# A change to a kernel

A Trainium2 kernel in raw Bass. Each change is traced through the code before it is run; then its result is given, and at the end why.

## The inputs

From the reference program:

~~~python
D_MODEL = 2048
BATCH = 1
SEQ = 256
DEPTH = 1
D_MIX = D_MODEL
POOL_WIDTH = D_MIX // 4
POOL_WINDOWS = (2, 4, 8, 16)
POOL_GROUPS = len(POOL_WINDOWS)
POOL_GROUP_DIM = POOL_WIDTH // POOL_GROUPS
CONV_WIDTH = D_MIX // 4
CONV_HEADS = 4
CONV_K = 3
NSA_WIDTH = D_MIX - POOL_WIDTH - CONV_WIDTH
HEAD_DIM = 128
NSA_HEADS = NSA_WIDTH // HEAD_DIM
NSA_KV_HEADS = 2
NSA_GROUP = NSA_HEADS // NSA_KV_HEADS
KV_DIM = NSA_KV_HEADS * HEAD_DIM
N_BRANCH = 3
CMP_LEN = 32
CMP_STRIDE = 16
CMP_HIDDEN = 256
SEL_LEN = 64
N_SELECT = 16
SEL_FORCE = 1.0e4
WINDOW = 512
WIN_Q_BLOCK = 128
SEL_Q_BLOCK = 32
D_IN = POOL_WIDTH + 3 * CONV_WIDTH + NSA_WIDTH + 6 * KV_DIM + N_BRANCH * NSA_HEADS
N_GROUPS_MOE = 4
EXPERTS_PER_GROUP = 8
N_EXPERTS = N_GROUPS_MOE * EXPERTS_PER_GROUP
D_EXPERT = 256
TOP_K_EXPERTS = 2
EPS = 1e-6
NEG = -1e30
kernel_name = 'hybrid_pool_conv_nsa_hmoe'
_drawn_inputs = setup_inputs
def setup_inputs(seed: int = 0) -> dict:
    key = jax.random.key(seed)
    ks = jax.random.split(key, 24)
    L = DEPTH
    def nrm(k, shape, fan_in):
        return jax.random.normal(k, shape, jnp.float32) * (fan_in ** -0.5)
    def gain(k, shape):
        return 1.0 + 0.05 * jax.random.normal(k, shape, jnp.float32)
    return {
        'x': jax.random.normal(ks[0], (BATCH, SEQ, D_MODEL), jnp.float32),
        'norm1_w': gain(ks[1], (L, D_MODEL)),
        'w_in': nrm(ks[2], (L, D_MODEL, D_IN), D_MODEL),
        'pool_w': nrm(ks[3], (L, POOL_GROUPS, POOL_GROUP_DIM, POOL_GROUP_DIM), POOL_GROUP_DIM),
        'pool_scale': gain(ks[4], (L, POOL_WIDTH)),
        'conv_w': nrm(ks[5], (L, CONV_K, CONV_WIDTH), CONV_K),
        'cmp_pe_k': 0.02 * jax.random.normal(ks[6], (L, CMP_LEN, HEAD_DIM), jnp.float32),
        'cmp_w1_k': nrm(ks[7], (L, CMP_LEN, HEAD_DIM, CMP_HIDDEN), CMP_LEN * HEAD_DIM),
        'cmp_w2_k': nrm(ks[8], (L, CMP_HIDDEN, HEAD_DIM), CMP_HIDDEN),
        'cmp_pe_v': 0.02 * jax.random.normal(ks[9], (L, CMP_LEN, HEAD_DIM), jnp.float32),
        'cmp_w1_v': nrm(ks[10], (L, CMP_LEN, HEAD_DIM, CMP_HIDDEN), CMP_LEN * HEAD_DIM),
        'cmp_w2_v': nrm(ks[11], (L, CMP_HIDDEN, HEAD_DIM), CMP_HIDDEN),
        'q_norm_w': gain(ks[12], (L, HEAD_DIM)),
        'k_norm_w': gain(ks[13], (L, N_BRANCH, HEAD_DIM)),
        'w_out': nrm(ks[14], (L, D_MIX, D_MODEL), D_MIX),
        'norm2_w': gain(ks[15], (L, D_MODEL)),
        'router_grp_w': nrm(ks[16], (L, D_MODEL, N_GROUPS_MOE), D_MODEL),
        'router_grp_b': 0.01 * jax.random.normal(ks[17], (L, N_GROUPS_MOE), jnp.float32),
        'router_exp_w': nrm(ks[18], (L, D_MODEL, N_EXPERTS), D_MODEL),
        'router_exp_b': 0.01 * jax.random.normal(ks[19], (L, N_EXPERTS), jnp.float32),
        'exp_w_gate': nrm(ks[20], (L, N_EXPERTS, D_MODEL, D_EXPERT), D_MODEL),
        'exp_w_up': nrm(ks[21], (L, N_EXPERTS, D_MODEL, D_EXPERT), D_MODEL),
        'exp_w_down': nrm(ks[22], (L, N_EXPERTS, D_EXPERT, D_MODEL), D_EXPERT),
    }
def setup_inputs(seed=0):
    import zlib
    import numpy as np
    out = dict(_drawn_inputs(seed))
    spreads = {}
    factors = {'cmp_pe_k': 7.327,
     'cmp_pe_v': 8.0,
     'q_norm_w': 4.905,
     'k_norm_w': 5.041,
     'router_grp_b': 8.0,
     'router_exp_b': 8.0}
    for name, (base, spread) in spreads.items():
        noise = np.random.default_rng([zlib.crc32(name.encode()), seed]).standard_normal(out[name].shape)
        drawn = base * np.exp(spread * noise) if base else spread * noise
        out[name] = __import__('jax').numpy.asarray(drawn.astype(out[name].dtype))
    for name, factor in factors.items():
        out[name] = (out[name] * factor).astype(out[name].dtype)
    return out
~~~

## The kernel

This version passes the check below. Parts that the changes do not touch are left out, as marked.

~~~python
from contextlib import ExitStack
import numpy as np
import concourse.bass as bass
from concourse import mybir
F32 = mybir.dt.float32
F32R = mybir.dt.float32r
I32 = mybir.dt.int32
ACT = mybir.ActivationFunctionType
ALU = mybir.AluOpType
AX = mybir.AxisListType.X
P = 128
S = 256
TT = S // P
D = 2048
KC = D // P
HD = 128
NH, NKV = 8, 2
G4 = NH // NKV
WINDOWS = (2, 4, 8, 16)
CMP_LEN, CMP_STRIDE = 32, 16
NC_ = (S - CMP_LEN) // CMP_STRIDE + 1
CH = 256
NGRP, EPG = 4, 8
NEXP = NGRP * EPG
F = 256
EPS = 1e-6
# ... lines 27 to 31 left out
NGATE = 3 * NH
TILE = 2048
RAW, SPL = 6, 3
N_IN, N_CMP, N_OUT = 36, 8, 16
T_CMP = N_IN
T_OUT = T_CMP + N_CMP
T_MOE = T_OUT + N_OUT
PER_GRP = 6 * EPG
LEAD = SPL
R_PE, R_CONV, R_PSC, R_QN, R_KN, N_ROWS = 0, 64, 76, 80, 81, 84
N_ROWLOADS = 6
N_SMALL = 10
def layer_kernel(nc, x, norm1_w, w_in, pool_w, pool_scale, conv_w, cmp_pe_k, cmp_w1_k, cmp_w2_k,
# ... lines 45 to 47 left out
    with ctx:
        def sem(name):
            return ctx.enter_context(nc.semaphore(name))
        def keep(name, shape, dt=F32):
            return ctx.enter_context(nc.sbuf_tensor(name, shape, dt))
        raw = keep("raw", [P, RAW, TILE])
        w_hi = keep("w_hi", [P, SPL, TILE], F32R)
        w_lo = keep("w_lo", [P, SPL, TILE], F32R)
        x1 = keep("x1", [P, TT, D])
        ident = keep("ident", [P, P])
        causal = keep("causal", [P, P])
        cmask = keep("cmask", [P, 2, TT, NC_])
        upper = keep("upper", [P, P])
        ones = keep("ones", [P, P])
        iota = keep("iota", [P, P])
        zero_r = keep("zero_r", [P, P], F32R)
        edge = keep("edge", [P, 4, 16])
        rows = keep("rows", [N_ROWS, P])
        cols = keep("cols", [P, N_ROWS])
        w2 = keep("w2", [P, 2, 2, HD])
        gates = keep("gates", [P, TT, NGATE])
        rbias = keep("rbias", [P, NGRP + NEXP])
        st = keep("st", [P, 64])
# ... lines 71 to 84 left out
        ((xT_hi, xT_lo), (blk_hi, blk_lo, prob, pT_sb), (_, x1T, junk), (hn, xg_hi, xg_lo)) = region(
            32768,
            [("xT_hi", [P, KC, S], F32R), ("xT_lo", [P, KC, S], F32R)],
            [("blk_hi", [P, 2, CMP_LEN, 2 * NC_], F32R), ("blk_lo", [P, 2, CMP_LEN, 2 * NC_], F32R),
             ("prob", [P, 2, G4, S], F32), ("pT_sb", [P, 2, TT, G4 * P], F32)],
# ... lines 90 to 102 stand in the diff
        )
        ((qT,), (norm2b,), (sel, selT, hgate, hval, hT_hi, hT_lo)) = region(
            8192,
            [("qT", [P, NH, S], F32)],
# ... lines 107 to 110 left out
        ((kT, vnat, znat, cT, poolw, hs, hsT, vc, kcn, kcT, smx), (rt, rw36)) = region(
            23040,
            [("kT", [P, 2, NKV, S], F32), ("vnat", [P, TT, 2, NKV * HD], F32),
             ("znat", [P, TT, 512], F32), ("cT", [P, 4, S], F32),
             ("poolw", [P, 4, P], F32), ("hs", [2 * NC_, 2, CH], F32), ("hsT", [P, 4, 2 * NC_], F32),
             ("vc", [NC_, NKV, HD], F32), ("kcn", [2 * NC_, HD], F32), ("kcT", [P, 2 * NC_], F32),
# ... lines 117 to 120 left out
        ps = ctx.enter_context(nc.psum_tensor("ps", [P, 8, 512], F32))
        raw_in = [sem(f"raw_in{i}") for i in range(RAW)]
        hi_ready, lo_ready, tile_used = sem("hi_ready"), sem("lo_ready"), sem("tile_used")
        x_in = [sem(f"x_in{t}") for t in range(TT)]
        norm1_in, rows_in, small_in, norm2_in = sem("norm1_in"), sem("rows_in"), sem("small_in"), sem("norm2_in")
        ident_ready, masks_ready = sem("ident_ready"), sem("masks_ready")
        pool_step, dve_step, act_step = sem("pool_step"), sem("dve_step"), sem("act_step")
        xsq_ready, xms_ready, xrt_ready, xrstd_ready = sem("xsq_ready"), sem("xms_ready"), sem("xrt_ready"), sem("xrstd_ready")
        xpose_done, xhi_ready, xlo_ready = sem("xpose_done"), sem("xhi_ready"), sem("xlo_ready")
        cols_done, cols_ready = sem("cols_done"), sem("cols_ready")
        znat_ready, post_done, zT_used = sem("znat_ready"), sem("post_done"), sem("zT_used")
        sq_ready, ms_ready, rt_ready = sem("sq_ready"), sem("ms_ready"), sem("rt_ready")
        v_kept, cT_ready, pT_ready, kvcT_ready = sem("v_kept"), sem("cT_ready"), sem("pT_ready"), sem("kvcT_ready")
# ... lines 134 to 146 stand in the diff
        logit_done, lexp_in, lexp_ready = sem("logit_done"), sem("lexp_in"), sem("lexp_ready")
        onehot_ready, rank_done, rank_kept = sem("onehot_ready"), sem("rank_done"), sem("rank_kept")
        cmb_ready, routed = sem("cmb_ready"), sem("routed")
        grp_cols, sel_ready, selT_done, selT_ready = sem("grp_cols"), sem("sel_ready"), sem("selT_done"), sem("selT_ready")
        share_done, share_ready = sem("share_done"), sem("share_ready")
        gather_done, xghi_ready, xglo_ready = sem("gather_done"), sem("xghi_ready"), sem("xglo_ready")
        silu_ready, h_ready, hT_done = sem("silu_ready"), sem("h_ready"), sem("hT_done")
# ... lines 154 to 156 left out
        col = lambda k: cols[:, k:k + 1]
        def over(ap, dim, shape):
            return ap.unsqueeze(dim).to_broadcast(shape)
        def tile_views(t, kind):
            if kind == "rows":
                return t.rearrange("p (c n) -> p c n", c=4)
            if kind == "gu":
                return t.rearrange("p (w c n) -> p w c n", w=2, c=4)
            return t.rearrange("p (f n) -> p f n", f=2)
        w_in_v = w_in.rearrange("(p c) n -> p c n", c=KC)
        w1_v = [w.rearrange("l d e -> d l e") for w in (cmp_w1_k, cmp_w1_v)]
        w_out_v = w_out.rearrange("(c p) n -> p c n", p=P)
        gate_v = exp_w_gate.rearrange("e (p c) n -> e p c n", c=KC)
# ... lines 170 to 175 stand in the diff
            return n0 + (4 if isinstance(e, int) and e == 0 else 6 * e + 2)
        block = ctx.enter_context(nc.Block())
        @block.sync
        def _(sp):
            def slot_free(n):
                sp.wait_ge(lo_ready, n - RAW + 1)
            sp.dma_start(norm1c[:, :], norm1_w.rearrange("(p c) -> p c", c=KC)).then_inc(norm1_in, 16)
# ... lines 183 to 188 left out
            for n in range(T_MOE):
# ... lines 190 to 202 left out
                if n < T_CMP:
                    b, q = divmod(n, 4)
                    src = w_in_v[:, 4 * q:4 * q + 4, BLOCK_COL[b]:BLOCK_COL[b] + 512]
                elif n < T_OUT:
# ... lines 207 to 220 stand in the diff
                sp.dma_start(dst[:, 0], gate_v[e, :, 4 * c:4 * c + 4, :]).then_inc(raw_in[slot], 16)
                sp.dma_start(dst[:, 1], up_v[e, :, 4 * c:4 * c + 4, :]).then_inc(raw_in[slot], 16)
            def load_down(e, n, slot, half):
                slot_free(n)
                dst = tile_views(raw[:, slot, :], "down")
                for f in range(2):
                    sp.dma_start(dst[:, f, :], down_v[e, :, f, 1024 * half:1024 * half + 1024]).then_inc(raw_in[slot], 16)
# ... lines 228 to 250 left out
        def _(pool):
            steps = [0]
            def step(ins):
                steps[0] += 1
                ins.then_inc(pool_step, 1)
                pool.wait_ge(pool_step, steps[0])
            step(pool.memset(ident[:, :], 0.0))
            step(pool.affine_select(out=ident[:, :], in_=ident[:, :], compare_op=ALU.not_equal, fill=1.0,
# ... lines 259 to 264 stand in the diff
                                    base=0, pattern=[[-1, P]], channel_multiplier=1))
            step(pool.affine_select(out=upper[:, :], in_=ones[:, :], compare_op=ALU.is_ge, fill=0.0,
                                    base=-1, pattern=[[1, P]], channel_multiplier=-1))
            for k, fill in ((0, NEG), (1, 0.0)):
                step(pool.memset(cmask[:, k, :, :], float(k)))
                step(pool.affine_select(out=cmask[:, k, :, :], in_=cmask[:, k, :, :], compare_op=ALU.is_ge,
                                        fill=fill, base=1 - CMP_LEN, pattern=[[P, TT], [-CMP_STRIDE, NC_]],
                                        channel_multiplier=1))
# ... lines 273 to 278 left out
        def _(act):
# ... lines 280 to 287 left out
            def hi(n, slot=None, rslot=None, count=None):
                slot = n % SPL if slot is None else slot
                rslot = n % RAW if rslot is None else rslot
                act.wait_ge(raw_in[rslot], 16 * (n // RAW + 1) if count is None else count)
                if count is not None or n >= SPL:
                    act.wait_ge(tile_used, n - SPL + 1)
                act.activation(w_hi[:, slot, :], raw[:, rslot, :], ACT.Copy).then_inc(hi_ready, 1)
# ... lines 295 to 342 left out
            def zT_evac(b):
# ... lines 344 to 351 left out
                elif b in (KVS, KVW):
                    k = b - KVS
                    act.activation(kT[:, k, :, :], zT[:, 0:2, :], ACT.Copy, scale=col(R_KN + 1 + k)).then_inc(zT_used, 1)
                elif b == PU:
                    act.activation(pT[:, :, :], zT, ACT.Copy).then_inc(zT_used, 1)
                elif b == KVC:
                    act.activation(kvcT[:, :, :], zT, ACT.Copy).then_inc(zT_used, 1)
            for n in range(3, T_CMP + 2):
# ... lines 360 to 366 stand in the diff
                    if b % 3 >= 1:
# ... lines 368 to 402 stand in the diff
                act.wait_ge(max_ready, j + 1)
                if j >= 2:
# ... lines 405 to 411 stand in the diff
                tt, kind = (j // 3) % 2, j % 3
                act.wait_ge(pt_done, j + 1)
                if j >= 2:
                    act.wait_ge(pv_done, j - 1)
                if kind == 2:
                    act.activation(pT_sb[0:NC_, j % 2, 0, :], ps[0:NC_, 5, :], ACT.Copy).then_inc(pt_ready, 1)
                else:
                    act.activation(pT_sb[:, j % 2, 0:tt + 1, :], ps[:, 5:6 + tt, :], ACT.Copy).then_inc(pt_ready, 1)
            def o_hi(u):
                kv, tt = divmod(u, 2)
# ... lines 422 to 435 stand in the diff
                    act.wait_ge(x1Ta_ready, b - 1)
                for t in range(TT):
                    ins = act.activation(junk[:, 2 * (b % 2) + t, :], x1[:, t, 512 * b:512 * b + 512], ACT.Square,
                                         accum_out=st[:, 32 + 4 * t + b:33 + 4 * t + b])
                return ins
            def x1T_evac(b):
# ... lines 442 to 454 stand in the diff
            act.activation(st[:, 46:48], st[:, 44:46], ACT.Sqrt).then_inc(yrt_ready, 1)
            act.wait_ge(rstd_ready, 1)
            act.wait_ge(x1w_ready, 4)
            for t in range(TT):
                act.activation(hn[:, t, :], hn[:, t, :], ACT.Copy, scale=st[:, 58 + t:59 + t]).then_inc(hn_ready, 1)
# ... lines 460 to 535 left out
        def _(dve):
            steps = [0]
            def step(ins):
                steps[0] += 1
                ins.then_inc(dve_step, 1)
                dve.wait_ge(dve_step, steps[0])
            def lo(n, slot=None, rslot=None):
                slot = n % SPL if slot is None else slot
                rslot = n % RAW if rslot is None else rslot
                dve.wait_ge(hi_ready, n + 1)
                dve.tensor_tensor(w_lo[:, slot, :], raw[:, rslot, :], w_hi[:, slot, :].bitcast(F32),
                                  ALU.subtract).then_inc(lo_ready, 1)
# ... lines 548 to 627 left out
            def after_kvc():
                dve.wait_ge(zT_used, KVC + 2)
                for kv in range(2):
                    for lh in range(2):
                        for h in range(NKV):
                            src = kvcT[:, 2 * kv + h, :].rearrange("p (n l) -> p n l", l=CMP_STRIDE)[:, lh:lh + NC_, :]
                            pe = cols[:, R_PE + 32 * kv + 16 * lh:R_PE + 32 * kv + 16 * lh + 16]
                            dst = blkf[:, kv, 16 * lh:16 * lh + 16, NC_ * h:NC_ * h + NC_].rearrange("p l n -> p n l")
                            ins = dve.tensor_tensor(dst, src, over(pe, 1, [P, NC_, CMP_STRIDE]), ALU.add)
                ins.then_inc(blkf_ready, 1)
            for n in range(3, T_CMP + 2):
# ... lines 639 to 645 stand in the diff
                    z_evac(b)
                    if b == CV:
# ... lines 648 to 653 left out
            dve.sem_inc(zT_used, 1)
            dve.sem_inc(convy_ready, 1)
            dve.wait_ge(blkhi_ready, 1)
            dve.tensor_tensor(blk_lo[:, :, :, :], blkf[:, :, :, :], blk_hi[:, :, :, :].bitcast(F32),
# ... lines 658 to 686 stand in the diff
                if kind == 2:
                    s = score_view(j, NC_)
                    step(dve.tensor_tensor(s, s, over(cmask[:, 0, tt, :], 1, [P, G4, NC_]), ALU.add))
                else:
                    s = score_view(j, P * (tt + 1))
                    d = s[:, :, P * tt:P * tt + P]
                    step(dve.tensor_tensor(d, d, over(causal[:, :], 1, [P, G4, P]), ALU.add))
                dve.tensor_reduce(smx[:, 0, j, :], s, AX, ALU.max, negate=True).then_inc(max_ready, 1)
            def scale_probs(j):
                u, kind = divmod(j, 3)
                kv, tt = divmod(u, 2)
# ... lines 698 to 707 left out
                ins.then_inc(prob_ready, 1)
            def o_lo(u):
                kv, tt = divmod(u, 2)
                dve.wait_ge(ohi_ready, u + 1)
# ... lines 712 to 731 stand in the diff
                cs = slice(512 * b, 512 * b + 512)
                dve.wait_ge(x1_ready, b + 1)
                dve.wait_ge(norm2_in, 16)
                dve.tensor_tensor(hn[:, :, cs], x1[:, :, cs], over(norm2b[:, cs], 1, [P, TT, 512]), ALU.mult).then_inc(x1w_ready, 1)
# ... lines 736 to 750 stand in the diff
            dve.tensor_scalar(st[:, 44:46], st[:, 40:42], 1.0 / D, EPS, ALU.mult, ALU.add).then_inc(yms_ready, 1)
            x1T_evac(3)
            dve.wait_ge(yrt_ready, 1)
            rstd = st[:, 58:60]
# ... lines 755 to 941 left out
        def _(pe):
            def used(ins):
                ins.then_inc(tile_used, 1)
            def split3(dst, l_hi, l_lo, r_hi, r_lo, start, stop):
                pe.matmul(dst, l_hi, r_hi, start=start, stop=False, skip_group_check=True)
                pe.matmul(dst, l_hi, r_lo, start=False, stop=False, skip_group_check=True)
                return pe.matmul(dst, l_lo, r_hi, start=False, stop=stop, skip_group_check=True)
# ... lines 949 to 968 left out
            with pe.Fori(0, 3) as i:
                for k in range(3):
                    b = 3 * i + k
                    for q in range(4):
# ... lines 973 to 976 left out
                        r_hi, r_lo = (tile_views(w[:, place % SPL, :], "rows") for w in (w_hi, w_lo))
                        for c in range(4):
                            for t in range(TT):
                                tk = slice(P * t, P * t + P)
# ... lines 981 to 983 left out
                                if q == 3 and c == 3:
                                    last = ins
                        used(ins)
                    if k:
                        post(b - 1)
# ... lines 989 to 1041 stand in the diff
                        ins = pe.matmul(ps[:, 4, 16 * h:16 * h + NC_], q_, kcT[:, NC_ * kv:NC_ * kv + NC_],
# ... lines 1043 to 1049 stand in the diff
                tt, kind = (j // 3) % 2, j % 3
                pe.wait_ge(prob_ready, j + 1)
                if j:
                    pe.wait_ge(pt_ready, j)
                for h in range(G4):
                    if kind == 2:
                        ins = pe.transpose(ps[0:NC_, 5, P * h:P * h + P], prob[:, j % 2, h, 0:NC_], ident[:, :])
                    else:
                        for s in range(tt + 1):
                            ins = pe.transpose(ps[:, 5 + s, P * h:P * h + P], prob[:, j % 2, h, P * s:P * s + P],
                                               ident[:, :])
                ins.then_inc(pt_done, 1)
            def values(j):
                u, kind = divmod(j, 3)
                kv, tt = divmod(u, 2)
                pe.wait_ge(pt_ready, j + 1)
                if kind == 0 and u:
                    pe.wait_ge(olo_ready, u)
                if kind == 2:
                    ins = pe.matmul(ps[:, 7, :], vc[:, kv, :], pT_sb[0:NC_, j % 2, 0, :], start=False, stop=True)
                else:
                    for s in range(tt + 1):
# ... lines 1072 to 1084 stand in the diff
                    pe.wait_ge(x1Ta_ready, b)
                    pe.wait_ge(x1Tv_ready, b)
                for c in range(4):
                    for t in range(TT):
                        ins = pe.transpose(ps[:, 4 + c // 2, (c % 2) * S + t * P:(c % 2) * S + t * P + P],
                                           x1[:, t, 512 * b + c:512 * b + 512:4], ident[:, :])
                ins.then_inc(x1pose_done, 1)
            def logits(b):
                pe.wait_ge(x1Ta_ready, b + 1)
                pe.wait_ge(x1Tv_ready, b + 1)
                pe.wait_ge(rw36_ready, 1)
                for t in range(TT):
                    for c in range(4):
                        ins = pe.matmul(ps[:, 6 + t, 0:NGRP + NEXP], x1T[:, b % 2, c, P * t:P * t + P], rw36[:, 4 * b + c, :],
# ... lines 1099 to 1121 stand in the diff
            cmb = rt[:, 256:272].rearrange("p (t e) -> p t e", t=TT)
            pe.wait_ge(onehot_ready, 1)
            pe.matmul(ps[:, 2, 0:4], upper[:, :], Gm[:, 0, 0:4], start=True, stop=True)
# ... lines 1125 to 1266 left out
~~~

## The check

Each version is built for the chip and then run in the instruction-level simulator with its race detector on. The run must end, and the outputs must be finite and agree with the reference within bounds. A version can fail by a data race, a semaphore race, a deadlock, NaN or inf, wrong values, a read of memory that it has not written, or a refusal by the build. The simulator fills memory that was never written with NaN and refuses most reads of bytes that still belong to an earlier tile.

## Change 1, to the kernel above

~~~diff
--- before.py
+++ after.py
@@ -90,13 +90,13 @@
             [("pad3", [P, TT * D], F32), ("x1T", [P, 2, 4, S], F32), ("junk", [P, 4, 512], F32)],
             [("hn", [P, TT, D], F32), ("xg_hi", [P, KC, P], F32R), ("xg_lo", [P, KC, P], F32R)],
         )
-        ((xsq,), (kvcT, _, pA, pB, wg_lo, etmp, _, work, wgt, wg_hi), (_, blkf), (mix_hi, mix_lo),
+        ((xsq,), (kvcT, _, pA, pB, wg, etmp, _, work, wgt, gT), (_, blkf), (mix_hi, mix_lo),
          (yg_hi, yg_lo)) = region(
             32768,
             [("xsq", [P, TT, D], F32)],
             [("kvcT", [P, 4, S], F32), ("pad0", [P, 1024], F32), ("pA", [P, 4, S], F32), ("pB", [P, 4, S], F32),
-             ("wg_lo", [P, KC, NGATE], F32R), ("etmp", [P, 4, 16], F32), ("pad1", [P, 2048 - 384 - 64], F32),
-             ("work", [P, 4, S], F32), ("wgt", [P, KC, NGATE], F32), ("wg_hi", [P, KC, NGATE], F32R)],
+             ("wg", [P, KC, 64], F32R), ("etmp", [P, 4, 16], F32), ("pad1", [P, 2048 - 1024 - 64], F32),
+             ("work", [P, 4, S], F32), ("wgt", [P, KC, NGATE], F32), ("gT", [P, S], F32)],
             [("pad2", [P, 2048], F32), ("blkf", [P, 2, CMP_LEN, 2 * NC_], F32)],
             [("mix_hi", [P, KC, S], F32R), ("mix_lo", [P, KC, S], F32R)],
             [("yg_hi", [P, D], F32R), ("yg_lo", [P, D], F32R)],
@@ -134,13 +134,14 @@
         pooled_ready, pooly_done, poolhi_ready = sem("pooled_ready"), sem("pooly_done"), sem("poolhi_ready")
         convy_ready, convhi_ready = sem("convy_ready"), sem("convhi_ready")
         wghi_ready, wglo_ready, gate_done, gexp_ready = sem("wghi_ready"), sem("wglo_ready"), sem("gate_done"), sem("gexp_ready")
+        gT_done, gT_ready, pool_kept, mixlo_ready = sem("gT_done"), sem("gT_ready"), sem("pool_kept"), sem("mixlo_ready")
         blkf_ready, blkhi_ready, blklo_ready = sem("blkf_ready"), sem("blkhi_ready"), sem("blklo_ready")
         hs_ready, hsT_done, hsT_ready = sem("hs_ready"), sem("hsT_done"), sem("hsT_ready")
         kcv_done, kcsq_ready, kcms_ready, kcrt_ready = sem("kcv_done"), sem("kcsq_ready"), sem("kcms_ready"), sem("kcrt_ready")
         kcn_ready, kcT_done, kcT_ready, vc_ready = sem("kcn_ready"), sem("kcT_done"), sem("kcT_ready"), sem("vc_ready")
         score_done, max_ready, exp_ready, prob_ready = sem("score_done"), sem("max_ready"), sem("exp_ready"), sem("prob_ready")
         pt_done, pt_ready, pv_done, ohi_ready, olo_ready = sem("pt_done"), sem("pt_ready"), sem("pv_done"), sem("ohi_ready"), sem("olo_ready")
-        x1_ready = sem("x1_ready")
+        half_added, x1_ready = sem("half_added"), sem("x1_ready")
         ysq_ready, yms_ready, yrt_ready = sem("ysq_ready"), sem("yms_ready"), sem("yrt_ready")
         rstd_ready, x1w_ready, hn_ready = sem("rstd_ready"), sem("x1w_ready"), sem("hn_ready")
         x1pose_done, x1Ta_ready, x1Tv_ready, rw36_ready = sem("x1pose_done"), sem("x1Ta_ready"), sem("x1Tv_ready"), sem("rw36_ready")
@@ -170,6 +171,8 @@
         up_v = exp_w_up.rearrange("e (p c) n -> e p c n", c=KC)
         down_v = exp_w_down.rearrange("e (p f) n -> e p f n", f=2)
         out_v = out.rearrange("(t p) n -> p t n", p=P)
+        def out_tile(i):
+            return (i // 2, i % 2) if i < N_OUT // 2 else ((i - N_OUT // 2) // 2, 2 + i % 2)
         def first_of(q):
             return T_MOE + PER_GRP * q
         def gu_tiles(n0, e):
@@ -207,14 +210,13 @@
                     kv, q = divmod(n - T_CMP, 4)
                     src = w1_v[kv][:, 8 * q:8 * q + 8, :]
                 else:
-                    b, q = divmod(n - T_OUT, 4)
+                    b, q = out_tile(n - T_OUT)
                     src = w_out_v[:, 4 * q:4 * q + 4, 512 * b:512 * b + 512]
                 dst = raw[:, n % RAW, :]
                 dst = dst.rearrange("p (l e) -> p l e", l=8) if T_CMP <= n < T_OUT else tile_views(dst, "rows")
                 sp.dma_start(dst, src).then_inc(raw_in[n % RAW], 16)
-                if n == T_OUT + LEAD + RAW:
-                    sp.wait_ge(olo_ready, 4)
-                    sp.dma_start(norm2b[:, :], norm2_w.partition_broadcast(P)).then_inc(norm2_in, 16)
+            sp.wait_ge(olo_ready, 4)
+            sp.dma_start(norm2b[:, :], norm2_w.partition_broadcast(P)).then_inc(norm2_in, 16)
             def load_gu(e, n, slot, c):
                 slot_free(n)
                 dst = tile_views(raw[:, slot, :], "gu")
@@ -259,6 +261,7 @@
                                     base=0, pattern=[[-1, P]], channel_multiplier=1))
             pool.sem_inc(ident_ready, 1)
             step(pool.memset(ones[:, :], 1.0))
+            step(pool.memset(wg[:, :, :].bitcast(F32), 0.0))
             step(pool.memset(zero_r[:, :].bitcast(F32), 0.0))
             step(pool.memset(causal[:, :], 0.0))
             step(pool.affine_select(out=causal[:, :], in_=causal[:, :], compare_op=ALU.is_ge, fill=NEG,
@@ -360,7 +363,8 @@
                 hi(n)
                 if n == 9:
                     act.wait_ge(small_in, 16 * N_SMALL)
-                    act.activation(wg_hi[:, :, :], wgt[:, :, :], ACT.Copy).then_inc(wghi_ready, 1)
+                    act.wait_ge(masks_ready, 1)
+                    act.activation(wg[:, :, 0:NGATE], wgt[:, :, :], ACT.Copy).then_inc(wghi_ready, 1)
                 if n >= 5 and n % 4 == 1:
                     b = (n - 5) // 4
                     z_evac(b)
@@ -368,35 +372,6 @@
                         zT_evac(b - 1)
                     if b % 3 == 2:
                         zT_evac(b)
-            act.wait_ge(blkf_ready, 1)
-            act.wait_ge(gate_done, 1)
-            act.activation(blk_hi[:, :, :, :], blkf[:, :, :, :], ACT.Copy).then_inc(blkhi_ready, 1)
-            act.wait_ge(pooly_done, 1)
-            for g in range(4):
-                act.activation(mix_hi[:, g, :], ps[:, g // 2, (g % 2) * S:(g % 2) * S + S], ACT.Copy,
-                               scale=col(R_PSC + g)).then_inc(poolhi_ready, 1)
-            act.wait_ge(convy_ready, 1)
-            act.activation(mix_hi[:, 4:8, :], work[:, :, :], ACT.Copy).then_inc(convhi_ready, 1)
-            for n in range(T_CMP + 2, T_OUT):
-                hi(n)
-            for kv in range(2):
-                act.wait_ge(tile_used, T_CMP + 4 * kv + 4)
-                act.activation(hs[:, kv, :], ps[0:2 * NC_, 4 + kv, 0:CH], ACT.Silu).then_inc(hs_ready, 1)
-            act.wait_ge(hsT_done, 1)
-            act.activation(hsT[:, :, :], ps[:, 6, 0:128].rearrange("p (k n) -> p k n", k=4)[:, :, 0:2 * NC_],
-                           ACT.Copy).then_inc(hsT_ready, 1)
-            act.wait_ge(kcv_done, 1)
-            act.activation(kcn[:, :], ps[0:2 * NC_, 7, 0:HD], ACT.Square, accum_out=st[0:2 * NC_, 24:25]).then_inc(kcsq_ready, 1)
-            act.wait_ge(kcms_ready, 1)
-            act.activation(st[0:2 * NC_, 26:27], st[0:2 * NC_, 25:26], ACT.Sqrt).then_inc(kcrt_ready, 1)
-            act.wait_ge(kcT_done, 1)
-            act.activation(kcT[:, :], ps[:, 6, 256:256 + 2 * NC_], ACT.Copy, scale=col(R_KN)).then_inc(kcT_ready, 1)
-            act.wait_ge(gate_done, 1)
-            for t in range(TT):
-                ins = act.activation(gates[:, t, :], ps[:, 2 + t, 0:NGATE], ACT.Exp, scale=st[:, 2 + t:3 + t])
-            ins.then_inc(gexp_ready, 1)
-            for n in range(T_OUT, T_OUT + LEAD):
-                hi(n)
             def exps(j):
                 tt, kind = (j // 3) % 2, j % 3
                 n = NC_ if kind == 2 else P * (tt + 1)
@@ -405,7 +380,7 @@
                     act.wait_ge(pt_done, j - 1)
                 for h in range(G4):
                     s = ps[:, 4, 16 * h:16 * h + n] if kind == 2 else \
-                        ps[:, 2 * kind + h // 2, (h % 2) * S:(h % 2) * S + n]
+                        ps[:, h // 2, (h % 2) * S:(h % 2) * S + n]
                     act.activation(prob[:, j % 2, h, 0:n], s, ACT.Exp, bias=smx[:, 0, j, h:h + 1],
                                    accum_out=smx[:, 1, j, h:h + 1]).then_inc(exp_ready, 1)
             def pt_evac(j):
@@ -422,14 +397,59 @@
                 act.wait_ge(pv_done, 3 * (u + 1))
                 act.activation(mix_hi[:, 8 + G4 * kv:8 + G4 * kv + G4, P * tt:P * tt + P],
                                ps[:, 7, :].rearrange("p (h t) -> p h t", h=G4), ACT.Copy).then_inc(ohi_ready, 1)
+            act.wait_ge(gT_done, 1)
+            act.activation(gT[0:64, :], ps[0:64, 2, 0:S], ACT.Copy).then_inc(gT_ready, 1)
+            act.wait_ge(blkf_ready, 1)
+            act.activation(blk_hi[:, :, :, :], blkf[:, :, :, :], ACT.Copy).then_inc(blkhi_ready, 1)
+            act.wait_ge(pooly_done, 1)
+            for g in range(4):
+                act.activation(mix_hi[:, g, :], ps[:, g // 2, (g % 2) * S:(g % 2) * S + S], ACT.Copy,
+                               scale=col(R_PSC + g)).then_inc(poolhi_ready, 1)
+            act.wait_ge(gate_done, 1)
+            for t in range(TT):
+                ins = act.activation(gates[:, t, :], ps[:, 3, 32 * t:32 * t + NGATE], ACT.Exp, scale=st[:, 2 + t:3 + t])
+            ins.then_inc(gexp_ready, 1)
+            act.wait_ge(convy_ready, 1)
+            act.activation(mix_hi[:, 4:8, :], work[:, :, :], ACT.Copy).then_inc(convhi_ready, 1)
+            hi(T_CMP + 2)
             exps(0)
-            for j in range(12):
-                if j < 11:
-                    exps(j + 1)
-                if j % 3 == 0 and j:
-                    o_hi(j // 3 - 1)
+            for n in range(T_CMP + 3, T_CMP + 7):
+                hi(n)
+            pt_evac(0)
+            exps(1)
+            for n in range(T_CMP + 7, T_OUT + 2):
+                hi(n)
+            act.wait_ge(tile_used, T_OUT)
+            act.activation(hs[:, :, :].rearrange("p k e -> p (k e)"), ps[0:2 * NC_, 4, :], ACT.Silu).then_inc(hs_ready, 1)
+            act.wait_ge(hsT_done, 1)
+            act.activation(hsT[:, :, :], ps[:, 6, 0:128].rearrange("p (k n) -> p k n", k=4)[:, :, 0:2 * NC_],
+                           ACT.Copy).then_inc(hsT_ready, 1)
+            pt_evac(1)
+            act.wait_ge(kcv_done, 1)
+            act.activation(kcn[:, :], ps[0:2 * NC_, 6, HD:2 * HD], ACT.Square, accum_out=st[0:2 * NC_, 24:25]).then_inc(kcsq_ready, 1)
+            act.wait_ge(kcms_ready, 1)
+            act.activation(st[0:2 * NC_, 26:27], st[0:2 * NC_, 25:26], ACT.Sqrt).then_inc(kcrt_ready, 1)
+            hi(T_OUT + 2)
+            act.wait_ge(kcT_done, 1)
+            act.activation(kcT[:, :], ps[:, 4, 0:2 * NC_], ACT.Copy, scale=col(R_KN)).then_inc(kcT_ready, 1)
+            exps(2)
+            hi(T_OUT + 3)
+            pt_evac(2)
+            exps(3)
+            o_hi(0)
+            for u in range(1, 4):
+                j = 3 * u
+                hi(T_OUT + 2 * u + 2)
                 pt_evac(j)
-            o_hi(3)
+                exps(j + 1)
+                exps(j + 2)
+                hi(T_OUT + 2 * u + 3)
+                pt_evac(j + 1)
+                pt_evac(j + 2)
+                if u < 3:
+                    exps(j + 3)
+                o_hi(u)
+            hi(T_OUT + 10)
             def squares(b):
                 act.wait_ge(x1_ready, b + 1)
                 if b >= 2:
@@ -442,13 +462,14 @@
                 act.wait_ge(x1pose_done, b + 1)
                 act.activation(x1T[:, b % 2, 0:2, :], ps[:, 4, :].rearrange("p (c t) -> p c t", c=2),
                                ACT.Copy).then_inc(x1Ta_ready, 1)
-            for n in range(T_OUT + LEAD, T_MOE + LEAD - 1):
-                hi(n, count=None if n < T_MOE else 160 + 32)
-                b, q = divmod(n - T_OUT - 6, 4)
-                if b >= 0 and q == 0:
+            for b in range(4):
+                m = T_OUT + 8 + 2 * b
+                hi(m + 3, count=None if m + 3 < T_MOE else 160 + 32)
+                if b:
+                    x1T_evac(b - 1)
+                if b < 3:
+                    hi(m + 4, count=None if m + 4 < T_MOE else 160 + 32)
                     squares(b)
-                if b >= 0 and q == 1:
-                    x1T_evac(b)
             squares(3).then_inc(ysq_ready, 1)
             x1T_evac(3)
             act.wait_ge(yms_ready, 1)
@@ -639,7 +660,7 @@
                 lo(n)
                 if n == 9:
                     dve.wait_ge(wghi_ready, 1)
-                    dve.tensor_tensor(wg_lo[:, :, :], wgt[:, :, :], wg_hi[:, :, :].bitcast(F32),
+                    dve.tensor_tensor(wg[:, :, 32:32 + NGATE], wgt[:, :, :], wg[:, :, 0:NGATE].bitcast(F32),
                                       ALU.subtract).then_inc(wglo_ready, 1)
                 if n >= 5 and n % 4 == 1:
                     b = (n - 5) // 4
@@ -658,29 +679,18 @@
                               ALU.subtract).then_inc(blklo_ready, 1)
             for g in range(4):
                 dve.wait_ge(poolhi_ready, 2 * (g // 2) + 2)
-                dve.scalar_tensor_tensor(out=mix_lo[:, g, :], in0=ps[:, g // 2, (g % 2) * S:(g % 2) * S + S],
-                                         scalar=col(R_PSC + g), in1=mix_hi[:, g, :].bitcast(F32),
-                                         op0=ALU.mult, op1=ALU.subtract)
-            dve.wait_ge(convhi_ready, 1)
-            step(dve.tensor_tensor(mix_lo[:, 4:8, :], work[:, :, :], mix_hi[:, 4:8, :].bitcast(F32), ALU.subtract))
-            for n in range(T_CMP + 2, T_OUT):
-                lo(n)
-            dve.wait_ge(kcsq_ready, 1)
-            dve.tensor_copy(vc[:, :, :], ps[0:NC_, 7, HD:3 * HD].rearrange("p (h d) -> p h d", h=2)).then_inc(vc_ready, 1)
-            dve.tensor_scalar(st[0:2 * NC_, 25:26], st[0:2 * NC_, 24:25], 1.0 / HD, EPS, ALU.mult, ALU.add).then_inc(kcms_ready, 1)
-            dve.wait_ge(kcrt_ready, 1)
-            step(dve.reciprocal(st[0:2 * NC_, 27:28], st[0:2 * NC_, 26:27]))
-            dve.tensor_scalar(kcn[:, :], ps[0:2 * NC_, 7, 0:HD], st[0:2 * NC_, 27:28], None, ALU.mult).then_inc(kcn_ready, 1)
+                ins = dve.scalar_tensor_tensor(out=mix_lo[:, g, :], in0=ps[:, g // 2, (g % 2) * S:(g % 2) * S + S],
+                                               scalar=col(R_PSC + g), in1=mix_hi[:, g, :].bitcast(F32),
+                                               op0=ALU.mult, op1=ALU.subtract)
+            ins.then_inc(pool_kept, 1)
             dve.wait_ge(gexp_ready, 1)
             step(dve.tensor_scalar(gates[:, :, :], gates[:, :, :], 1.0, None, ALU.add))
             step(dve.reciprocal(gates[:, :, :], gates[:, :, :]))
-            for n in range(T_OUT, T_OUT + LEAD):
-                lo(n)
             dve.wait_ge(masks_ready, 1)
             def score_view(j, n):
                 if j % 3 == 2:
                     return ps[:, 4, 0:64].rearrange("p (h n) -> p h n", h=G4)[:, :, 0:n]
-                return ps[:, 2 * (j % 3):2 * (j % 3) + 2, :].rearrange("p b (h s) -> p (b h) s", h=2)[:, :, 0:n]
+                return ps[:, 0:2, :].rearrange("p b (h s) -> p (b h) s", h=2)[:, :, 0:n]
             def mask_max(j):
                 tt, kind = (j // 3) % 2, j % 3
                 dve.wait_ge(score_done, j + 1)
@@ -712,20 +722,55 @@
                 hs_ = slice(8 + G4 * kv, 8 + G4 * kv + G4)
                 dve.tensor_tensor(mix_lo[:, hs_, P * tt:P * tt + P], ps[:, 7, :].rearrange("p (h t) -> p h t", h=G4),
                                   mix_hi[:, hs_, P * tt:P * tt + P].bitcast(F32), ALU.subtract).then_inc(olo_ready, 1)
+            def half_add(b):
+                dve.wait_ge(tile_used, T_OUT + 2 * b + 2)
+                v = x1[:, :, 512 * b:512 * b + 512]
+                dve.tensor_tensor(v, v, ps[:, 2:4, :], ALU.add).then_inc(half_added, 1)
             mask_max(0)
-            for j in range(12):
-                if j < 11:
-                    mask_max(j + 1)
+            dve.wait_ge(convhi_ready, 1)
+            dve.tensor_tensor(mix_lo[:, 4:8, :], work[:, :, :], mix_hi[:, 4:8, :].bitcast(F32), ALU.subtract).then_inc(mixlo_ready, 1)
+            lo(T_CMP + 2)
+            scale_probs(0)
+            for n in range(T_CMP + 3, T_CMP + 7):
+                lo(n)
+            mask_max(1)
+            scale_probs(1)
+            for n in range(T_CMP + 7, T_OUT + 2):
+                lo(n)
+            dve.wait_ge(kcsq_ready, 1)
+            dve.tensor_scalar(st[0:2 * NC_, 25:26], st[0:2 * NC_, 24:25], 1.0 / HD, EPS, ALU.mult, ALU.add).then_inc(kcms_ready, 1)
+            dve.tensor_copy(vc[:, :, :], ps[0:NC_, 6, 2 * HD:4 * HD].rearrange("p (h d) -> p h d", h=2)).then_inc(vc_ready, 1)
+            dve.wait_ge(kcrt_ready, 1)
+            step(dve.reciprocal(st[0:2 * NC_, 27:28], st[0:2 * NC_, 26:27]))
+            dve.tensor_scalar(kcn[:, :], ps[0:2 * NC_, 6, HD:2 * HD], st[0:2 * NC_, 27:28], None, ALU.mult).then_inc(kcn_ready, 1)
+            lo(T_OUT + 2)
+            half_add(0)
+            mask_max(2)
+            scale_probs(2)
+            mask_max(3)
+            lo(T_OUT + 3)
+            o_lo(0)
+            for u in range(1, 4):
+                j = 3 * u
                 scale_probs(j)
-                if j % 3 == 0 and j:
-                    o_lo(j // 3 - 1)
-            o_lo(3)
+                lo(T_OUT + 2 * u + 2)
+                mask_max(j + 1)
+                mask_max(j + 2)
+                scale_probs(j + 1)
+                lo(T_OUT + 2 * u + 3)
+                scale_probs(j + 2)
+                half_add(u)
+                if u < 3:
+                    mask_max(j + 3)
+                o_lo(u)
+            lo(T_OUT + 10)
             dve.wait_ge(small_in, 16 * N_SMALL)
             for w, cs in ((rgw, slice(0, NGRP)), (rew, slice(NGRP, NGRP + NEXP))):
                 ins = dve.tensor_tensor(rw36[:, :, cs], w[:, :, :], over(norm2c[:, :], 2, list(w.shape)), ALU.mult)
             ins.then_inc(rw36_ready, 1)
             def x1_add(b):
-                dve.wait_ge(tile_used, T_OUT + 4 * b + 4)
+                dve.wait_ge(tile_used, T_OUT + 8 + 2 * b + 2)
+                dve.wait_ge(half_added, 4)
                 v = x1[:, :, 512 * b:512 * b + 512]
                 dve.tensor_tensor(v, v, ps[:, 2 * (b % 2):2 * (b % 2) + 2, :], ALU.add).then_inc(x1_ready, 1)
             def x1_weighted(b):
@@ -736,15 +781,15 @@
             def x1T_evac(b):
                 dve.wait_ge(x1pose_done, b + 1)
                 dve.tensor_copy(x1T[:, b % 2, 2:4, :], ps[:, 5, :].rearrange("p (c t) -> p c t", c=2)).then_inc(x1Tv_ready, 1)
-            for n in range(T_OUT + LEAD, T_MOE + LEAD - 1):
-                lo(n)
-                b, q = divmod(n - T_OUT - 5, 4)
-                if b >= 0 and q == 0:
-                    x1_add(b)
-                if b >= 0 and q == 1:
+            for b in range(4):
+                m = T_OUT + 8 + 2 * b
+                lo(m + 3)
+                if b:
+                    x1T_evac(b - 1)
+                x1_add(b)
+                if b < 3:
+                    lo(m + 4)
                     x1_weighted(b)
-                if b >= 0 and q == 2:
-                    x1T_evac(b)
             x1_weighted(3)
             dve.wait_ge(ysq_ready, 1)
             step(dve.tensor_reduce(st[:, 40:42], st[:, 32:40].rearrange("p (t b) -> p t b", t=TT), AX, ALU.add))
@@ -989,53 +1034,29 @@
                     if k == 2:
                         post(b)
             pe.wait_ge(wglo_ready, 1)
-            for t in range(TT):
-                for c in range(KC):
-                    tk = slice(P * t, P * t + P)
-                    ins = split3(ps[:, 2 + t, 0:NGATE], xT_hi[:, c, tk], xT_lo[:, c, tk], wg_hi[:, c, :], wg_lo[:, c, :],
-                                 start=(c == 0), stop=(c == KC - 1))
-            ins.then_inc(gate_done, 1)
+            for c in range(KC):
+                pe.matmul(ps[0:64, 2, 0:S], wg[:, c, :], xT_hi[:, c, :], start=(c == 0), stop=False, skip_group_check=True)
+                ins = pe.matmul(ps[0:32, 2, 0:S], wg[:, c, 0:32], xT_lo[:, c, :], start=False, stop=(c == KC - 1),
+                                skip_group_check=True)
+            ins.then_inc(gT_done, 1)
             pe.wait_ge(pooled_ready, 1)
             for g in range(4):
                 ins = pe.matmul(ps[:, g // 2, (g % 2) * S:(g % 2) * S + S], poolw[:, g, :], pT[:, g, :],
                                 start=True, stop=True)
             ins.then_inc(pooly_done, 1)
-            pe.wait_ge(blklo_ready, 1)
-            for kv in range(2):
-                for q in range(4):
-                    n = T_CMP + 4 * kv + q
-                    pe.wait_ge(lo_ready, n + 1)
-                    for l in range(8):
-                        ins = split3(ps[0:2 * NC_, 4 + kv, 0:CH], blk_hi[:, kv, 8 * q + l, :], blk_lo[:, kv, 8 * q + l, :],
-                                     w_hi[:, n % SPL, CH * l:CH * l + CH], w_lo[:, n % SPL, CH * l:CH * l + CH],
-                                     start=(q == 0 and l == 0), stop=(q == 3 and l == 7))
-                    used(ins)
-            pe.wait_ge(hs_ready, 2)
-            pe.wait_ge(zT_used, 10)
-            for kv in range(2):
-                for c in range(2):
-                    ins = pe.transpose(ps[:, 6, 32 * (2 * kv + c):32 * (2 * kv + c) + 2 * NC_],
-                                       hs[:, kv, P * c:P * c + P], ident[0:2 * NC_, 0:2 * NC_])
-            ins.then_inc(hsT_done, 1)
-            pe.wait_ge(hsT_ready, 1)
-            for c in range(2):
-                pe.matmul(ps[0:2 * NC_, 7, 0:HD], hsT[:, c, :], w2[:, 0, c, :], start=(c == 0), stop=(c == 1))
-            for h in range(NKV):
-                for c in range(2):
-                    ins = pe.matmul(ps[0:NC_, 7, HD * (1 + h):HD * (2 + h)], hsT[:, 2 + c, NC_ * h:NC_ * h + NC_],
-                                    w2[:, 1, c, :], start=(c == 0), stop=(c == 1))
-            ins.then_inc(kcv_done, 1)
-            pe.wait_ge(kcn_ready, 1)
-            pe.transpose(ps[:, 6, 256:256 + 2 * NC_], kcn[:, :], ident[0:2 * NC_, 0:2 * NC_]).then_inc(kcT_done, 1)
-            pe.wait_ge(kcT_ready, 1)
-            pe.wait_ge(vc_ready, 1)
-            pe.wait_ge(gexp_ready, 1)
-            pe.wait_ge(convhi_ready, 1)
+            pe.wait_ge(gT_ready, 1)
+            for t in range(TT):
+                for k in range(2):
+                    rs = slice(32 * k, 32 * k + NGATE)
+                    ins = pe.matmul(ps[:, 3, 32 * t:32 * t + NGATE], gT[rs, P * t:P * t + P], ident[rs, rs],
+                                    start=(k == 0), stop=(k == 1))
+            ins.then_inc(gate_done, 1)
             def scores(j):
                 u, kind = divmod(j, 3)
                 kv, tt = divmod(u, 2)
-                if j >= 3:
-                    pe.wait_ge(prob_ready, j - 2)
+                last = {0: j - 2, 1: j - 1, 2: j - 3}[kind]
+                if last >= 0:
+                    pe.wait_ge(exp_ready, 4 * (last + 1))
                 for h in range(G4):
                     q_ = qT[:, G4 * kv + h, P * tt:P * tt + P]
                     if kind == 2:
@@ -1043,7 +1064,7 @@
                                         start=True, stop=True)
                     else:
                         n = P * (tt + 1)
-                        ins = pe.matmul(ps[:, 2 * kind + h // 2, (h % 2) * S:(h % 2) * S + n], q_,
+                        ins = pe.matmul(ps[:, h // 2, (h % 2) * S:(h % 2) * S + n], q_,
                                         kT[:, kind, kv, 0:n], start=True, stop=True)
                 ins.then_inc(score_done, 1)
             def probs_T(j):
@@ -1072,13 +1093,79 @@
                         ins = pe.matmul(ps[:, 7, :], vnat[:, s, kind, HD * kv:HD * kv + HD], pT_sb[:, j % 2, s, :],
                                         start=(kind == 0 and s == 0), stop=False)
                 ins.then_inc(pv_done, 1)
+            def out_sums(i):
+                n = T_OUT + i
+                b, q = out_tile(i)
+                pe.wait_ge(lo_ready, n + 1)
+                r_hi, r_lo = (tile_views(w[:, n % SPL, :], "rows") for w in (w_hi, w_lo))
+                bank = 2 if q < 2 else 2 * (b % 2)
+                for c in range(4):
+                    for t in range(TT):
+                        tk = slice(P * t, P * t + P)
+                        ins = split3(ps[:, bank + t, :], mix_hi[:, 4 * q + c, tk], mix_lo[:, 4 * q + c, tk],
+                                     r_hi[:, c, :], r_lo[:, c, :], start=(q % 2 == 0 and c == 0), stop=(q % 2 == 1 and c == 3))
+                used(ins)
+            def compress(kv):
+                for q in range(4):
+                    n = T_CMP + 4 * kv + q
+                    pe.wait_ge(lo_ready, n + 1)
+                    for l in range(8):
+                        ins = split3(ps[0:2 * NC_, 4, CH * kv:CH * kv + CH], blk_hi[:, kv, 8 * q + l, :], blk_lo[:, kv, 8 * q + l, :],
+                                     w_hi[:, n % SPL, CH * l:CH * l + CH], w_lo[:, n % SPL, CH * l:CH * l + CH],
+                                     start=(q == 0 and l == 0), stop=(q == 3 and l == 7))
+                    used(ins)
+            pe.wait_ge(pool_kept, 1)
             scores(0)
+            pe.wait_ge(blklo_ready, 1)
+            compress(0)
             scores(1)
-            for j in range(12):
+            probs_T(0)
+            values(0)
+            compress(1)
+            pe.wait_ge(hs_ready, 1)
+            pe.wait_ge(zT_used, 10)
+            for kv in range(2):
+                for c in range(2):
+                    ins = pe.transpose(ps[:, 6, 32 * (2 * kv + c):32 * (2 * kv + c) + 2 * NC_],
+                                       hs[:, kv, P * c:P * c + P], ident[0:2 * NC_, 0:2 * NC_])
+            ins.then_inc(hsT_done, 1)
+            probs_T(1)
+            pe.wait_ge(hsT_ready, 1)
+            for c in range(2):
+                pe.matmul(ps[0:2 * NC_, 6, HD:2 * HD], hsT[:, c, :], w2[:, 0, c, :], start=(c == 0), stop=(c == 1))
+            for h in range(NKV):
+                for c in range(2):
+                    ins = pe.matmul(ps[0:NC_, 6, HD * (2 + h):HD * (3 + h)], hsT[:, 2 + c, NC_ * h:NC_ * h + NC_],
+                                    w2[:, 1, c, :], start=(c == 0), stop=(c == 1))
+            ins.then_inc(kcv_done, 1)
+            values(1)
+            pe.wait_ge(mixlo_ready, 1)
+            pe.wait_ge(gexp_ready, 1)
+            out_sums(0)
+            pe.wait_ge(kcn_ready, 1)
+            pe.transpose(ps[:, 4, 0:2 * NC_], kcn[:, :], ident[0:2 * NC_, 0:2 * NC_]).then_inc(kcT_done, 1)
+            out_sums(1)
+            pe.wait_ge(kcT_ready, 1)
+            pe.wait_ge(vc_ready, 1)
+            scores(2)
+            scores(3)
+            probs_T(2)
+            values(2)
+            for u in range(1, 4):
+                j = 3 * u
+                pe.wait_ge(half_added, u)
+                out_sums(2 * u)
+                scores(j + 1)
+                scores(j + 2)
                 probs_T(j)
-                if j < 10:
-                    scores(j + 2)
                 values(j)
+                out_sums(2 * u + 1)
+                if u < 3:
+                    scores(j + 3)
+                probs_T(j + 1)
+                values(j + 1)
+                probs_T(j + 2)
+                values(j + 2)
             def x1_transposed(b):
                 pe.wait_ge(x1_ready, b + 1)
                 if b:
@@ -1099,23 +1186,16 @@
                                         start=(b == 0 and c == 0), stop=(b == 3 and c == 3))
                 return ins
             pe.wait_ge(olo_ready, 4)
+            pe.wait_ge(half_added, 4)
             for b in range(4):
                 if b >= 2:
                     pe.wait_ge(x1_ready, b - 1)
-                for q in range(4):
-                    n = T_OUT + 4 * b + q
-                    pe.wait_ge(lo_ready, n + 1)
-                    r_hi, r_lo = (tile_views(w[:, n % SPL, :], "rows") for w in (w_hi, w_lo))
-                    for c in range(4):
-                        for t in range(TT):
-                            tk = slice(P * t, P * t + P)
-                            ins = split3(ps[:, 2 * (b % 2) + t, :], mix_hi[:, 4 * q + c, tk], mix_lo[:, 4 * q + c, tk],
-                                         r_hi[:, c, :], r_lo[:, c, :], start=(q == 0 and c == 0), stop=(q == 3 and c == 3))
-                    used(ins)
-                    if b and q == 0:
-                        x1_transposed(b - 1)
-                    if b and q == 1:
-                        logits(b - 1)
+                out_sums(8 + 2 * b)
+                if b:
+                    x1_transposed(b - 1)
+                out_sums(9 + 2 * b)
+                if b:
+                    logits(b - 1)
             x1_transposed(3)
             logits(3).then_inc(logit_done, 1)
             Gm = rt[:, 272:282].rearrange("p (t g) -> p t g", t=TT)
~~~

### Trace

1. Hunks in order.
- Region: `wg_hi`/`wg_lo` become `wg` [P,16,64] F32R; `gT` [P,256] is new; `pad1` shrinks.
- Semaphores `gT_done`, `gT_ready`, `pool_kept`, `mixlo_ready`, `half_added`; helper `out_tile`.
- SP: w_out tiles are reordered; the `norm2b` load moves after the loop.
- Pool: memset of `wg`. ACT n==9: waits `masks_ready`, writes `wg[:, :, 0:NGATE]`.
- ACT, DVE and PE: gates are computed transposed through banks 2 and 3; scores kinds 0 and 1 share banks 0,1; compression uses bank 4 only; hsT and kcv share bank 6; the attention is interleaved with compression and the first half of w_out, which `half_add` adds into x1.
- Tail: the second half of w_out runs in loops over b.

2. Layout in bytes. kvcT 0-4096, pad0 to 8192, pA to 12288, pB to 16384, `wg` 16384-20480, etmp to 20736, pad1 3840 to 24576, work to 28672, wgt to 30208, gT to 31232. This fits 32768. xsq ends at 16384, so the early memset of `wg` touches no live data. Also overlaid here are mix_hi 0-16384 and mix_lo 16384-32768.
- mix_lo[0:4] covers `wg` exactly. DVE writes it after `poolhi_ready`, which follows `pooly_done`, issued on PE after the gate matmuls; matmuls complete in program order.
- mix_lo[4:8] covers etmp and is written after `convhi_ready`, when the convolution is finished.
- mix_lo[8:12] covers work; DVE's own read and ACT's convhi read precede `o_lo(0)`.
- mix_lo[12:16] covers wgt and gT; `gexp_ready` follows the last read of gT.
- mix_hi[0:4] over kvcT waits `blkf_ready`. mix_hi[8:16] over blkf is first written by `o_hi(0)`, after PE passed `blklo_ready`. Closed.

3. Are the unused columns of `wg` written? Pool zeroes all 64, waits on its step, and the new `act.wait_ge(masks_ready, 1)` precedes ACT's columns 0:24. Pool steps in order and the increment lies in omitted lines among the mask work; DVE already relies on it for the masks that are built after `wg`. DVE fills 32:56 after `wghi_ready`. PE waits `wglo_ready`.

4. Gate arithmetic. `pe.matmul(ps[0:64, 2, 0:S], wg...)` gives hi·hi in rows 0-23 and lo·hi in rows 32-55. The second matmul adds hi·x_lo to rows 0-31. Only c=0 of the first has start, clearing quadrants 0 and 1 once; later ones add. M=64 and M=32 both start at partition 0. ACT copies 64 rows after `gT_done`. PE waits `gT_ready`, then transposes rows 0:24 and 32:56 with identity slices and sums both in bank 3, columns 32t. Operands match in start partition (0 and 32). The three products of the old split are all present.

5. Row tiles: k=0 uses rows 0-23, k=1 rows 32-55, both writing bank 3 on all quadrants. The Trainium skill's PSUM page warns that writes of different row tiles into one bank × quadrant may collide when concurrent. Nothing but PE queue order separates them. On silicon this is a hazard. Whether the race detector models overlap inside the PE queue is not shown by any line; it stays as a possible B.

6. Does clearing disturb anything? t=1,k=0 clears bits in bank 3 after t=0's pair is finished; data stay. `compress(1)` clears bank 4 bits after kv=0's sums are complete, and `hs` reads 512 columns after `tile_used` 44 = 36+8. Bank 7 holds an open group across values(0), values(1), values(2); kcv moved to bank 6, so nothing else writes bank 7 in between.

7. Early scores. `scores(0)` writes banks 0,1 after `pool_kept`, on the last DVE read of them. qT, kT and the evacuations of zT precede it through ACT's `poolhi_ready` and DVE's own order, so `values(0)` in bank 7 before `zT_used` 10 is ordered too. `prob` and `pT_sb` lie over xT, whose last reads precede `gT_done`.

8. Score bank reuse. scores(1): last=0, exp_ready 4. scores(3): last=1, exp_ready 8. scores(4): last=3, 16. scores(5): last=2, 12. scores(6): last=4, 20. Each equals four exps of the previous tenant of that bank. Bank 4: kcT is evacuated (`kcT_ready`) before scores(2). Bank 6: for tt=0 `probs_T` writes bank 5 only; probs_T(3), the first to write bank 6, follows `kcn_ready` and `vc_ready`.

9. Deadlock, first section. ACT hi(38) needs tile_used 36. exps(0) needs max_ready 1, from mask_max(0), which DVE runs before its convhi wait. hi(39) to hi(42) need tile_used 37 to 40, all from compress(0), which needs lo(36) to lo(39). pt_evac(0) needs probs_T(0), which needs scale_probs(0), placed before lo(39). exps(1) then feeds scale_probs(1). hi(43) to hi(45) need 41 to 43 from compress(1). hs needs 44. hsT_done, hsT, pt_evac(1), kcv_done follow in matching order. out_sums(0) needs lo(44), done. hi(46) precedes kcT_done on ACT; out_sums(1) needs lo(45), so half_add(0) gets 46.

10. Loop u=1, j=3. PE: half_added 1, out_sums(2) with lo_ready 47, scores(4), scores(5), probs_T(3). ACT: hi(48) at tile_used 46, pt_evac(3), exps(4) at max_ready 5, exps(5), hi(49) at 47, pt_evac(4), pt_evac(5), exps(6), o_hi(1). DVE: scale(3), lo(48), mask 4 and 5, scale(4), lo(49), scale(5), half_add(1) at 48, mask_max(6), o_lo(1). out_sums(3) needs lo_ready 48, from lo(47). values(3) needs olo_ready 1, done before. pt_evac(5) needs pv_done 4, which values(4) gives without it. No cycle. u=3 ends with hi(53) at 51, half_add(3) at 52, hi(54) at 52.

11. prob and pT_sb parity: exps(5) waits pt_done 4, covering probs_T(3); pt_evac(3) waits pv_done 2, covering values(1). Correct.

12. Out tiles. i=0..7 gives q 0,1 of b 0..3; i=8..15 gives q 2,3. SP and PE use the same `out_tile`. First half always in banks 2,3, guarded by `half_added` u; second half in banks 0,1 for b=0, and 2,3 for b=1 after `half_added` 4. start and stop hit q%2 = 0 and 1. The sums cover all 16 chunks.

13. Tail. b=0: hi(55) at 53, hi(56) at 54, x1_add(0) at 54. b=1: PE out_sums(10), transposed(0), out_sums(11), logits(0); ACT hi(57) at 55, x1T_evac(0), hi(58) at 56. b=3: hi(61) at 59, lo(61), x1T_evac(2), x1_add(3) at 60. hi(60) and hi(61) pass the same count of 192 as before. squares(2) waits x1Ta_ready 1, reached by x1T_evac(0). No cycle.

14. norm2b over qT: SP waits olo_ready 4, after all scores. Its last loop load, n=59, needs lo_ready 54, and DVE has finished lo(53) before x1_weighted(0) waits `norm2_in`. Closed.

15. Forecast. The counts, banks and overlays hold. The riskiest new access is the pair of row tiles accumulating in bank 3, ordered only by PE's queue; the values are right in program order. The riskiest overlay, mix_lo[0:4] on `wg`, closes at `dve.wait_ge(poolhi_ready, ...)`. A pass is the likelier result, with B the main alternative.

Verdict before the run: it passes the check (chance of passing: 78 in 100).

### Result

The version failed with a data race.

~~~text
PsumBankConflict: PSUM bank conflict (core 0): PE WRITE(ps) and the earlier PE WRITE(ps) both use PSUM bank 3, partitions 0-31, and nothing orders them: the earlier instruction is PE instruction #1006 and engine PE is only synchronized with PE instructions through #1001. PSUM collision: two Tensor Engine matmuls from different row tiles (stationary operands at SBUF partitions 0 and 32, tiling mode 32x128) write the same PSUM bank quadrant (partitions 0-127 and 0-127) without ordering. The PE array runs different row tiles of one tiling mode concurrently; on trn2 this is NRT error 1004 (PSUM_COLLISION) at 4 or more fp32 columns per matmul and silently wrong sums at 1-2 columns.
Prior Instruction I-3114 :  PE Matmult wait:S[gT_ready]>=1 out=[dt.float32@ps_set+1536:[[4096, 128], [1, 24]]] in=[dt.float32@ident_set:[[128, 24], [1, 24]], dt.float32@gT_set:[[256, 24], [1, 128]]] start_tensor_calc=True stop_tensor_calc=False tile_size=(32, 128) tile_position=(0, 0) 
Current Instruction I-3115 :  PE Matmult out=[dt.float32@ps_set+1536:[[4096, 128], [1, 24]]] in=[dt.float32@ident_set+4128:[[128, 24], [1, 24]], dt.float32@gT_set+8192:[[256, 24], [1, 128]]] start_tensor_calc=False stop_tensor_calc=True tile_size=(32, 128) tile_position=(32, 0) 
~~~

## Trying a fix

Step 5 found it. I-3114 reads `gT` and `ident` at partition 0, I-3115 at 32, through `rs`, at tile positions (0, 0) and (32, 0). Both write bank 3 unordered. A repair must put both matmuls on one row tile; a start pinned at partition 0 does.

~~~diff
--- before.py
+++ after.py
@@ -1049,5 +1049,5 @@
                 for k in range(2):
                     rs = slice(32 * k, 32 * k + NGATE)
-                    ins = pe.matmul(ps[:, 3, 32 * t:32 * t + NGATE], gT[rs, P * t:P * t + P], ident[rs, rs],
+                    ins = pe.matmul(ps[:, 3, 32 * t:32 * t + NGATE], gT[0:64, P * t:P * t + P], ident[0:64, rs],
                                     start=(k == 0), stop=(k == 1))
             ins.then_inc(gate_done, 1)
~~~

Both matmuls now contract partitions 0 to 63 from one start, so queue order covers their writes to bank 3. `ident[0:64, rs]` picks rows 0-23, then 32-55, of `gT`, so the sum is unchanged. Rows 24-31 and 56-63 are now read too: ACT copied all 64, and they are finite because Pool zeroed those `wg` columns. The main risk is a later fault in the interleaved attention that this collision hid. Chance of passing: 80 in 100.

The patched version passed the check.

The run confirms that both matmuls per `t`, now read from partition 0, pass the check with the right values; the patched version was not run on a chip. The patch cures the fault: a second row tile no longer exists, and no wait was added. The fix's text says that a repair must put both matmuls on one row tile, which is too strict: a semaphore wait on the earlier matmul's completion at each crossing of row tiles would also meet the rule. It gives up nothing of the change: the transposed gate sum and the interleaving stay. No other printed matmul starts an operand away from partition 0.

## Why change 1 failed

The rule is in the Trainium skill's PSUM page: different row tiles may not access one bank at the same time, and software must order them. Before the change, every gate matmul contracted all 128 partitions, so there was only one row tile and queue order was enough.

A chip would be harmed: the skill page measured error 1004 at 4 or more fp32 columns, and here there are 24.

The trace in hindsight. Step 5 found the exact pair and cited the rule, then left it as "a possible B" because no line shows whether the detector models overlap inside the PE queue. The skill page already says that software must synchronize different row tiles, and the printed loop has no wait between the two matmuls; a known hardware error on 24 columns should have carried the verdict. Step 15 weakened it again with "the values are right in program order".

Step 4 noted that the operands match in start partition, which settles the tile position and not the ordering. Step 6 misses the same fault when it says that t=1,k=0 clears bits "after t=0's pair is finished": t=0,k=1 starts at row 32 and t=1,k=0 at row 0, so these too are different row tiles on bank 3 with only queue order between them. The patch removes this crossing as well.

Step 10 miscounts one wait: `pt_evac(5)` needs `pv_done` 4, which `values(3)` gives, not `values(4)`; the wait is met earlier than stated, so its conclusion of no cycle stands. Step 14 holds: `slot_free(59)` waits for `lo_ready` 54, which `lo(53)` gives. The queue, overlay and bank orders in steps 2 and 7 to 13 agree with the patched version, which keeps those lines and passed.

To carry over. When the stationary operands of a kernel's matmuls start at different partitions, as when a contraction is split by rows, check that no two from different row tiles of one tiling mode write the same PSUM bank and quadrant without a semaphore wait or an explicit drain between them; PE queue order is not enough.
